# A change to a kernel

A Trainium2 kernel in raw Bass. Each change is traced through the code before it is run; then its result is given, and at the end why.

## The inputs

From the reference program:

~~~python
D_MODEL = 1024
BATCH = 1
SEQ = 1024
DEPTH = 2
GRID_W = 64
Q_BLOCK = 128
HEAD_DIM = 64
EPS = 1e-6
ROPE_THETA = 10000.0
A_HEADS = 8
A_KV_HEADS = 2
A_GROUPS = A_HEADS // A_KV_HEADS
A_Q = A_HEADS * HEAD_DIM
A_KV = A_KV_HEADS * HEAD_DIM
A_OUT = A_Q
B_HEADS = 8
B_NOPE = 64
B_ROPE = 32
B_V = 64
B_Q_LORA = 256
B_KV_LORA = 128
B_OUT = B_HEADS * B_V
C_HEADS = 16
C_KV_HEADS = 4
C_GROUPS = C_HEADS // C_KV_HEADS
C_Q = C_HEADS * HEAD_DIM
C_KV = C_KV_HEADS * HEAD_DIM
WINDOW = 128
EVEN_IN = A_Q + 2 * A_KV + A_OUT + B_Q_LORA + B_KV_LORA + B_ROPE + B_OUT
EVEN_MIX = A_OUT + B_OUT
ODD_IN = C_Q + 2 * C_KV + C_Q
ODD_MIX = C_Q
N_EVEN = (DEPTH + 1) // 2
N_ODD = DEPTH // 2
DEPTH_2 = 1
CHUNK = 64
D_MIX = D_MODEL
D_LRU = D_MIX // 2
LRU_BLOCKS = 8
LRU_BLOCK = D_LRU // LRU_BLOCKS
CONV_WIDTH = 4
LRU_C = 8.0
GLA_HEADS = 4
GLA_DV = (D_MIX - D_LRU) // GLA_HEADS
GLA_DK = GLA_DV // 2
GLA_K = GLA_HEADS * GLA_DK
GLA_V = GLA_HEADS * GLA_DV
GATE_RANK = 16
GATE_TAU = 16.0
def setup_inputs(seed=0):
    out = dict(first_inputs(seed))
    for name, value in second_inputs(seed + 1).items():
        if name != "x":
            out[name + "_2"] = value
    return out
def setup_inputs(seed=0):
    import zlib
    import numpy as np
    out = dict(_drawn_inputs(seed))
    spreads = {}
    factors = {'norm_w': 8.0,
     'a_q_norm': 8.0,
     'a_k_norm': 8.0,
     'b_q_lora_norm': 8.0,
     'b_kv_lora_norm': 8.0,
     'c_sink': 8.0,
     'norm1_2': 2.899,
     'lru_ba_2': 36.326,
     'lru_bi_2': 32.542,
     'gla_b_alpha_2': 8.0,
     'gla_norm_2': 6.818,
     'norm2_2': 4.29,
     'final_norm_2': 7.767,
     'conv_b_2': 3.217}
    for name, (base, spread) in spreads.items():
        noise = np.random.default_rng([zlib.crc32(name.encode()), seed]).standard_normal(out[name].shape)
        drawn = base * np.exp(spread * noise) if base else spread * noise
        out[name] = __import__('jax').numpy.asarray(drawn.astype(out[name].dtype))
    for name, factor in factors.items():
        out[name] = (out[name] * factor).astype(out[name].dtype)
    return out
~~~

## The kernel

This version passes the check below. Parts that the changes do not touch are left out, as marked.

~~~python
from contextlib import ExitStack
import numpy as np
import concourse.bass as bass
from concourse import mybir
F32 = mybir.dt.float32
F32R = mybir.dt.float32r
ALU = mybir.AluOpType
ACT = mybir.ActivationFunctionType
AX_X = mybir.AxisListType.X
P = 128
SEQ = 1024
DM = 1024
TT = SEQ // P
DT = DM // P
HALF = 512
HD = 64
EPS = 1e-6
GRID_W = 64
# ... lines 19 to 33 left out
def shape_constants():
# ... lines 35 to 51 left out
    row, col = tok // GRID_W, tok % GRID_W
# ... lines 53 to 55 left out
    at = angles(tok, B_ROPE)
# ... lines 57 to 65 left out
    at, where = 0, {}
# ... lines 67 to 73 left out
    def up(self, *key, by=1):
        self.n += by
        self.values[key] = self.n
        return self.sem, by
    def landed(self, *key):
        return self.up(*key, by=16)
    def at(self, *key):
        return self.sem, (1 if self.known is None else self.known[key])
# ... lines 82 to 88 left out
    def up(self, *key):
        return self.chain.up(self.name, *key)
    def at(self, *key):
        return self.chain.at(self.name, *key)
def rows(i, n=P):
    return slice(i * n, (i + 1) * n)
def halves(h):
    return slice(h * HALF, (h + 1) * HALF)
def build(nc, d, where, known):
# ... lines 98 to 109 left out
    ps = ctx.enter_context(nc.psum_tensor("ps", [P, 8, HALF], F32))
    def pair(b, r=slice(0, P)):
        return ps[r, b:b + 2, :].rearrange("p b n -> p (b n)")
# ... lines 113 to 115 left out
    GS = place("GS", 1.0, [P, 2, DT])
    ONEC = place("ONEC", 1.0625, [P, 1])
    CS = place("CS", 1.09375, [P, DT])
    MS, SR, RC, RC2 = (place(n, 1.125 + 0.03125 * i, [P, TT]) for i, n in enumerate(("MS", "SR", "RC", "RC2")))
# ... lines 120 to 133 left out
    SQX = place("SQX", 35, [P, 3, SEQ])
# ... lines 135 to 144 left out
    FIRST = Stage(X, SQX, HH, HL)
    LAST = Stage(place("XF", 143.5, [P, DT, SEQ]), place("SQF", 67.25, [P, 3, SEQ]), None, None)
# ... lines 147 to 172 left out
    def act_high(t):
# ... lines 174 to 180 left out
        act.activation(high[:, :, :], raw[:, :, :], ACT.Copy).then_inc(*w_high.up(t))
# ... lines 182 to 214 left out
    def act_evict(t, dst, func=ACT.Copy, scale=1.0):
        act.wait_ge(*w_used.at(t))
        act.activation(dst, pair(2 * (t % 2), slice(0, tiles[t].m)), func, scale=scale).then_inc(*ev_act.up(t))
# ... lines 218 to 257 left out
    sq_made, sq_summed = signal("sq_made"), signal("sq_summed")
    tok_summed, ms_made, sr_made, rc_made = signal("tok_summed"), signal("ms_made"), signal("sr_made"), signal("rc_made")
    spread_made, spread_turned = signal("spread_made"), signal("spread_turned")
    def act_square(n, f, buffer=None, gain=1.0, made=sq_made, summed=sq_summed, at=FIRST):
# ... lines 262 to 264 left out
        act.activation(buffer[:, f % 2, :], at.x[:, f, :], ACT.Square, scale=gain).then_inc(*made.up(n, f))
    def act_last_square(n, h, buffer=None, gain=1.0, made=sq_made, summed=sq_summed, at=FIRST):
        buffer, f = buffer or at.sq, DT - 1
        act.wait_ge(*summed.at(n, f - 2))
        act.activation(buffer[:, f % 2, halves(h)], at.x[:, f, halves(h)], ACT.Square, scale=gain).then_inc(*made.up(n, f, h))
    def dve_add_last_square(n, h, buffer=SQX, made=sq_made, summed=sq_summed):
        f = DT - 1
        dve.wait_ge(*made.at(n, f, h))
        dve.wait_ge(*summed.at(n, f - 1))
        dve.tensor_tensor(buffer[:, 2, halves(h)], buffer[:, 2, halves(h)], buffer[:, f % 2, halves(h)], ALU.add).then_inc(
            *summed.up(n, f, h))
    def dve_no_squares(n, buffer=SQX, summed=sq_summed):
        dve.memset(buffer[:, 2, :], 0.0).then_inc(*summed.up(n, -1))
    def dve_add_square(n, f, buffer=SQX, made=sq_made, summed=sq_summed):
        dve.wait_ge(*made.at(n, f))
        dve.wait_ge(*summed.at(n, f - 1))
        dve.tensor_tensor(buffer[:, 2, :], buffer[:, 2, :], buffer[:, f % 2, :], ALU.add).then_inc(*summed.up(n, f))
    def pe_stay_awake(n, bank):
        for _ in range(n):
            pe.matmul(ps[:, bank, 0:P], IDENT[:, :], IDENT[:, :], start=True, stop=True)
    def pe_token_sums(n, bank, buffer=SQX, summed=sq_summed, by_halves=True):
        if not by_halves:
            pe.wait_ge(*summed.at(n, DT - 1))
        for t in range(TT):
            if by_halves and t % 4 == 0:
                pe.wait_ge(*summed.at(n, DT - 1, t // 4))
            last = pe.matmul(ps[:, bank, t:t + 1], buffer[:, 2, rows(t)], ONEC[:, 0:1], start=True, stop=True)
        last.then_inc(*tok_summed.up(n))
    def act_root(n):
        act.wait_ge(*ms_made.at(n))
        act.activation(SR[:, :], MS[:, :], ACT.Sqrt).then_inc(*sr_made.up(n))
    def dve_inverse_root(n, sums, out):
        dve.tensor_scalar(MS[:, :], sums, 1.0 / DM, EPS, ALU.mult, ALU.add).then_inc(*ms_made.up(n))
        dve.wait_ge(*sr_made.at(n))
        dve.reciprocal(out[:, :], SR[:, :]).then_inc(*rc_made.up(n))
    def dve_spread(n, rc, at=FIRST, spot=None):
        spot = at.sq[:, 0, :] if spot is None else spot
        dve.wait_ge(*rc_made.at(n))
# ... lines 303 to 305 left out
    def pe_spread(n, at=FIRST, spot=None, bank=6):
# ... lines 307 to 313 left out
    def dve_normalize(n, gain, shift, turned=None, at=FIRST):
        dve.wait_ge(*spread_turned.at(turned or n))
        for f in range(DT + 1):
# ... lines 317 to 321 left out
            if f:
                p = f - 1
                dve.wait_ge(*n_high.at(n, p))
                dve.scalar_tensor_tensor(at.low[:, p, :], T1[:, p % 2, :], shift[:, p:p + 1] if shift is not None else 0.0,
                                         at.high[:, p, :].bitcast(F32), ALU.add, ALU.subtract).then_inc(*n_low.up(n, p))
# ... lines 327 to 334 left out
    def act_split_mix(n, mix):
        for f in range(DT):
            act.activation(HH[:, f, :], mix(f), ACT.Copy).then_inc(*m_high.up(n, f))
# ... lines 338 to 341 left out
    def dve_last_residual(t, gate=None, at=FIRST):
        f = DT - 1
        dve.wait_ge(*w_used.at(t))
        for h in range(2):
            dve.scalar_tensor_tensor(at.x[:, f, halves(h)], ps[:, 2 * (t % 2) + h, :], gate[:, f:f + 1] if gate is not None else 1.0,
                                     at.x[:, f, halves(h)], ALU.mult, ALU.add).then_inc(*(ev_dve.up(t) if h else ev_dve.up(t, 0)))
    def dve_residual(t, f, gate=None, at=FIRST):
        dve.wait_ge(*w_used.at(t))
        dve.scalar_tensor_tensor(at.x[:, f, :], pair(2 * (t % 2)), gate[:, f:f + 1] if gate is not None else 1.0, at.x[:, f, :],
                                 ALU.mult, ALU.add).then_inc(*ev_dve.up(t))
# ... lines 352 to 378 left out
    col, packs = {}, []
# ... lines 380 to 389 left out
        col[name] = COLB[:, r0 + j:r0 + j + 1]
# ... lines 391 to 401 left out
    def sp_mod_rows(n):
# ... lines 403 to 405 left out
        sp.dma_start(MKW[:, n % 2, :], d["ada_w"][layer, rows(k), part * DM:(part + 1) * DM]).then_inc(*mk_loaded[n % 2].landed(n))
    def dve_mod_rows(n):
# ... lines 408 to 410 left out
        if k:
            dve.wait_ge(*mk_used.at(n - 1))
            dve.scalar_tensor_tensor(MKA[:, :], w, c, MKA[:, :], ALU.mult, ALU.add).then_inc(*mk_used.up(n))
# ... lines 414 to 424 left out
    def dve_mod_part(m):
# ... lines 426 to 428 left out
        dve.tensor_tensor(MOD[:, c], ps[:, 6, 0:DT], col["ada_b"][:, c], ALU.add).then_inc(*mod_made.up("part", m))
# ... lines 430 to 432 left out
    def dve_mod_gain(layer):
        dve.scalar_tensor_tensor(GS[:, layer, :], MOD[:, 24 * layer + 8:24 * layer + 16], 1.0,
                                 col["norm_w"][:, 8 * layer:8 * layer + 8], ALU.add, ALU.mult).then_inc(
            *mod_made.up(layer, "gain"))
        dve.wait_ge(*mod_made.at(layer, "gain"))
    def sp_start():
# ... lines 439 to 445 left out
        for k in range(DT):
            if k >= 4:
                sp.wait_ge(*awk_used.at(k - 4))
            sp.dma_start(AWK[:, k % 4, :], d["ada_w"][0, rows(k), 0:2 * DM]).then_inc(*awk_loaded[k % 4].landed(k))
# ... lines 450 to 473 left out
    def act_start():
        for t in range(TT):
# ... lines 476 to 479 left out
            if t == 2:
                act.wait_ge(*cols_copied.at())
                act.activation(CS[:, :], col["c"], ACT.Silu).then_inc(*cs_made.up())
        act_root(0)
        for f in range(DT):
            act.wait_ge(*x_turned.at(f))
            act.activation(X[:, f, :], pair(2 * (f % 2)), ACT.Copy).then_inc(*x_copied.up(f))
    def dve_start():
# ... lines 488 to 494 left out
        for k in range(DT):
# ... lines 496 to 501 left out
            elif k < DT - 1:
                dve.scalar_tensor_tensor(ACK[:, :], w, c, ACK[:, :], ALU.mult, ALU.add).then_inc(*awk_used.up(k))
            else:
                for half in range(2):
                    n = slice(half * DM, (half + 1) * DM)
                    dve.scalar_tensor_tensor(ACK[:, n], w[:, n], c, ACK[:, n], ALU.mult, ALU.add).then_inc(
# ... lines 508 to 517 left out
        dve.tensor_tensor(MOD[:, 0:16], ps[:, 4, 0:16], col["ada_b"][:, 0:16], ALU.add).then_inc(*mod_made.up(0, "sum", "first"))
        dve.wait_ge(*mod_made.at(0, "sum", "first"))
        dve_mod_gain(0)
    def dve_modulate():
        for f in range(DT + 1):
            if f < DT and f % 2:
# ... lines 524 to 526 left out
                dve.tensor_scalar(T1[:, f % 2, :], XN[:, f, :], GS[:, 0, f:f + 1], MOD[:, f:f + 1], ALU.mult,
                                  ALU.add).then_inc(*n_scaled.up(0, f))
# ... lines 529 to 533 left out
    def act_modulate():
        act.wait_ge(*mod_made.at(0, "gain"))
        for f in range(DT):
            if f % 2 == 0:
                if f >= 2:
                    act.wait_ge(*n_low.at(0, f - 2))
                act.activation(T1[:, 0, :], XN[:, f, :], ACT.Identity, bias=MOD[:, f:f + 1],
                               scale=GS[:, 0, f:f + 1]).then_inc(*act_scaled.up(f))
# ... lines 542 to 544 left out
            act.activation(HH[:, f, :], T1[:, f % 2, :], ACT.Copy).then_inc(*n_high.up(0, f))
# ... lines 546 to 590 left out
    def act_rope_copy(t, r, gain, rows_=slice(0, P), square=True, G=None):
        g = (G if G is not None else RG0)[rows_, (r + 1) % 2, :]
        act.wait_ge(*w_used.at(t))
        if not square:
            act.activation(g, pair(2 * (t % 2), rows_), ACT.Copy, scale=gain).then_inc(*ev_act.up(t))
            return
        act.activation(g, pair(2 * (t % 2), rows_), ACT.Copy, scale=gain).then_inc(*rope_copied.up(r))
# ... lines 598 to 613 left out
    def dve_rope_norm(r):
        ms, sr, rc = (SMR[:, j, :] for j in range(3))
        dve.tensor_scalar(ms, ps[:, 4, 0:2 * TT], 1.0 / HD, EPS, ALU.mult, ALU.add).then_inc(*rope_ms.up(r))
        dve.wait_ge(*rope_sr.at(r))
        dve.reciprocal(rc, sr).then_inc(*rope_rc.up(r))
# ... lines 619 to 621 left out
    def act_rope_root(r):
        act.wait_ge(*rope_ms.at(r))
        act.activation(SMR[:, 1, :], SMR[:, 0, :], ACT.Sqrt).then_inc(*rope_sr.up(r))
    def dve_rope_add(r, dst, cos, sin, rows_=slice(0, P)):
# ... lines 626 to 629 left out
        dve.tensor_tensor(dst, t2, g, ALU.add).then_inc(*rope_added.up(r))
# ... lines 631 to 682 left out
    def act_latent(c):
        t = EVEN_LAT[c]
        act.wait_ge(*w_used.at(t))
        act.activation(LAT[:, c, :], pair(2 * (t % 2)), ACT.Copy).then_inc(*lat_copied.up(c))
        act.activation(SQ2[:, c, :], pair(2 * (t % 2)), ACT.Square).then_inc(*ev_act.up(t))
    def act_latent_roots():
        for n in range(2):
            act.wait_ge(*lat_ms.at(n))
            act.activation(SML[:, n, 1, :], SML[:, n, 0, :], ACT.Sqrt).then_inc(*lat_sr.up(n))
    def act_latent_highs():
        for j, hi in enumerate((CQH[:, 0, :], CQH[:, 1, :], CKH[:, 0, :])):
            act.wait_ge(*lat_scaled.at(j))
            act.activation(hi, LAT[:, j, :], ACT.Copy).then_inc(*lat_high.up(j))
    def act_even_proj():
# ... lines 697 to 699 left out
        for j, t in enumerate(EVEN_PROJ):
# ... lines 701 to 708 left out
            elif j == 12:
                act.activation(KRS[0:32, :], KRR[0:32, :], ACT.Copy).then_inc(*krs_high.up(0))
                act.activation(KRS[32:64, :], KRR[0:32, :], ACT.Copy).then_inc(*krs_high.up(1))
# ... lines 712 to 738 left out
    def dve_latent_sums():
# ... lines 740 to 742 left out
        dve.tensor_tensor(S1[:, :], ps[:, 4, 0:TT], S1[:, :], ALU.add).then_inc(*lat_ms.up("both"))
        dve.wait_ge(*lat_ms.at("both"))
        dve.tensor_scalar(SML[:, 0, 0, :], S1[:, :], 1.0 / B_QL, EPS, ALU.mult, ALU.add).then_inc(*lat_ms.up(0))
        dve.wait_ge(*lat_summed.at(2))
        dve.tensor_scalar(SML[:, 1, 0, :], ps[:, 6, 0:TT], 1.0 / B_KVL, EPS, ALU.mult, ALU.add).then_inc(*lat_ms.up(1))
        for n in range(2):
            dve.wait_ge(*lat_sr.at(n))
            dve.reciprocal(SML[:, n, 2, :], SML[:, n, 1, :]).then_inc(*lat_rc.up(n))
# ... lines 751 to 764 left out
    def dve_even_proj():
        dve_modulate()
        dve.tensor_scalar(QKG[:, 0:4], col["a_q_norm"].to_broadcast([P, 4]), HD ** -0.5, None, ALU.mult)
        dve.tensor_copy(QKG[:, 4:5], col["a_k_norm"]).then_inc(*qk_gains.up())
# ... lines 769 to 853 left out
    def act_query(D, h, piece):
        g, base = D.tag, (h % 2) * HD
        if piece < 2:
            if h >= 2 and piece == 0:
                act.wait_ge(*s_done.at(g, 8 * (h - 2) + 7))
            act.activation(D.QD1[h % 2][rows(piece, HD), :], D.q(h), ACT.Copy).then_inc(*q_high.up(g, h, piece))
        elif piece == 2:
            act.activation(D.KS[h % 2][base:base + HD, :], KN[base:base + HD, h // 2, :], ACT.Copy).then_inc(*k_high.up(g, h))
        else:
            src, at = QR[rows(h % 4, 32), h // 4, :], rope_parts_of(h)[piece - 3]
            act.activation(D.QRS[h % 2][at:at + 32, :], src, ACT.Copy).then_inc(*r_high.up(g, h, piece - 3))
# ... lines 865 to 936 left out
    def dve_dense(D):
        g = D.tag
        for s in range(N + 6):
# ... lines 940 to 952 left out
            if 3 <= s < N + 2 and s % 2 == 1:
# ... lines 954 to 958 left out
                dve.reciprocal(RI[:, c], RS[:, c]).then_inc(*ri_done.up(g, pg))
            if s >= 7 and s % 2 == 1:
# ... lines 961 to 969 left out
                dve.tensor_tensor(D.O2[o, pg % 2, :], ps[0:HD, 6 + pg % 2, 0:2 * P], D.OT[o, pg % 2, :],
                                  ALU.add).then_inc(*o2_done.up(g, pg))
    def act_dense(D, beside=None):
        g = D.tag
        for s in range(N + 6):
            c = slice(s % 4, s % 4 + 1)
            if 2 <= s < N + 2:
# ... lines 977 to 979 left out
                for j in range(2):
                    act.wait_ge(*t_done.at(g, p, j))
                    act.activation(D.PTH[p // 2 % 2][:, 4 * j:4 * j + 4, rows(p % 2)],
                                   ps[:, 4 + j, :].rearrange("p (k n) -> p k n", k=4), ACT.Copy).then_inc(*h_out.up(g, p, j))
# ... lines 984 to 989 left out
            if s >= 6 and s % 2 == 0:
# ... lines 991 to 994 left out
                act.activation(D.OT[rows(pg // 4 % 2, HD), pg % 2, :], ps[HD:P, 6 + pg % 2, 0:2 * P],
                               ACT.Copy).then_inc(*ot_done.up(g, pg))
# ... lines 997 to 1038 left out
    def act_a_key(g):
# ... lines 1040 to 1042 left out
        act.activation(A.KS[g][rows(g, HD), :], QKA[rows(g, HD), 4, :], ACT.Copy).then_inc(*k_high.up("A", g))
# ... lines 1044 to 1047 left out
    def act_attention_a():
        def beside(s):
            if s in (16, 18):
                act_high(B_PROJ[(s - 16) // 2])
            elif s == 20:
                act.wait_ge(*uv_in.at())
                act.activation(UVH[:, :], UV[:, :], ACT.Copy).then_inc(*uv_high.up())
# ... lines 1055 to 1109 left out
    def act_b_proj():
        for i, t in enumerate(B_PROJ):
# ... lines 1112 to 1125 left out
            if VB_AFTER <= i < VB_AFTER + 4:
                for v in range(2 * (i - VB_AFTER), 2 * (i - VB_AFTER) + 2):
                    act.wait_ge(*vb_done.at(v))
                    act.activation(VB[:, v, :], ps[:, 4 + v % 2, :], ACT.Copy).then_inc(*vb_copied.up(v))
# ... lines 1130 to 1138 left out
    def dve_b_proj():
        for piece in range(3):
            rest_query(dve, B, 0, piece)
        for r in range(2):
# ... lines 1143 to 1149 left out
            dve.tensor_tensor(dst, BT2[:, :], g, ALU.add).then_inc(*rope_added.up(f"B{r}"))
# ... lines 1151 to 1199 left out
    def dve_even_out():
# ... lines 1201 to 1210 left out
        dve.wait_ge(*tok_summed.at(1))
# ... lines 1212 to 1245 left out
    def act_odd_proj():
        act_two_tiles(ODD_PROJ[0])
        act_normalize(1, MOD[:, 24:32])
        act.activation(SP8[:, 0, :], col["lambda"], ACT.Abs).then_inc(*soft.up("abs"))
        act.wait_ge(*soft.at("abs"))
        act.activation(SP8[:, 1, :], SP8[:, 0, :], ACT.Exp, scale=-1.0).then_inc(*soft.up("exp"))
# ... lines 1252 to 1284 left out
    def dve_odd_proj():
# ... lines 1286 to 1288 left out
        dve.tensor_scalar(SP8[:, 2, :], SP8[:, 1, :], 2.0, None, ALU.add).then_inc(*soft.up("two"))
        dve.wait_ge(*soft.at("two"))
        dve.reciprocal(SP8[:, 3, :], SP8[:, 2, :]).then_inc(*soft.up("over"))
# ... lines 1292 to 1297 left out
        for k in range(terms - 1, -1, -1):
# ... lines 1299 to 1301 left out
            dve.tensor_scalar(SP8[:, 6, :], SP8[:, 6, :], 1.0 / (2 * k + 1), None, ALU.add).then_inc(*soft.up("sum", k))
# ... lines 1303 to 1306 left out
        dve.scalar_tensor_tensor(SP8[:, 7, :], SP8[:, 6, :], 2.0, SP8[:, 7, :], ALU.mult, ALU.add).then_inc(*soft.up("plus"))
# ... lines 1308 to 1439 left out
    def dve_c_inverse(g):
# ... lines 1441 to 1443 left out
        dve.reciprocal(C_RI[:, g % 2, :], C_RS[:, g % 2, :]).then_inc(*c_inverse.up(g))
# ... lines 1445 to 1452 left out
    def dve_c_add(g):
# ... lines 1454 to 1456 left out
        for e in range(2):
            high, low = (x.rearrange("p (t e n) -> p e t n", t=2, e=2)[:, e]
                         for x in (ps[0:HD, 6, :], C_OT[0:HD, :]))
            last = dve.tensor_tensor(C_O2[g % 2][rows(e, HD), :].rearrange("p (t n) -> p t n", t=2), high, low, ALU.add)
# ... lines 1461 to 1475 left out
    def act_c_keys(i):
        base = (i % 2) * HD
        for r in range(2):
            act.activation(C_KH[rows(r, HD), i, :], KC[base:base + HD, i // 2, :], ACT.Copy).then_inc(*c_key_high.up(i, r))
    def act_c_query(t):
# ... lines 1481 to 1484 left out
        act.activation(C_QH[t % 4][:, :], QC[:, t, :], ACT.Copy).then_inc(*c_query_high.up(t))
    def act_c_sinks(i):
# ... lines 1487 to 1489 left out
        act.activation(C_SB[:, :, WIN:WIN + 1], NSINK[:, 4 * i:4 * i + 4].unsqueeze(2), ACT.Copy).then_inc(*c_sink.up(i))
    def act_c_raise(u, j):
# ... lines 1492 to 1497 left out
        act.activation(C_PR[:, hd, c0:WIN + 1], C_SB[:, hd, c0:WIN + 1], ACT.Exp, bias=C_NM[:, g % 2, hd:hd + 1], scale=-1.0,
                       accum_out=C_RS[:, g % 2, hd:hd + 1]).then_inc(*c_raised.up(u, j))
    def act_c_high(u):
# ... lines 1501 to 1504 left out
        act.activation(high, turned, ACT.Copy).then_inc(*c_high.up(u))
    def act_c_move(g):
        act.wait_ge(*c_summed.at(g))
        act.activation(C_OT[0:HD, :], ps[HD:P, 6, :], ACT.Copy).then_inc(*c_moved.up(g))
# ... lines 1509 to 1605 left out
    def pe_odd_out():
        pe_stay_awake(7, 0)
        pe.wait_ge(*c_added.at(NG - 1))
        pe_stay_awake(9, 2 * (ODD_OUT[0] % 2))
        for f, t in enumerate(ODD_OUT):
            pe_tile(t, HH, HL, made=(lambda k: m_low.at(1, k)) if f == 0 else None)
        pe_stay_awake(8, 4)
        pe_token_sums(2, 4)
        pe_token_sums("gained", 5, SQG, sg_summed)
        pe_stay_awake(5, 0)
        pe_spread("gained")
        pe_stay_awake(3, 0)
        pe_spread(2, spot=SQX[:, 1, :], bank=4)
        pe_stay_awake(6, 0)
    def act_odd_out():
        act.wait_ge(*c_mixed.at(NG - 1))
        act_split_mix(1, mix_of)
        def gained(f, h=None):
            gain = col["final_norm"][:, f:f + 1]
            if h is None:
                act_square("gained", f, SQG, gain, sg_made, sg_summed)
            else:
                act_last_square("gained", h, SQG, gain, sg_made, sg_summed)
        act_out_tiles(ODD_OUT, 2, gained)
        act_root("gained")
        act_root(2)
# ... lines 1632 to 1635 left out
    def dve_odd_out():
# ... lines 1637 to 1640 left out
        dve.tensor_tensor(GAINS[:, :], col["final_norm"], col["norm1"], ALU.mult).then_inc(*gains_made.up())
        dve.wait_ge(*x_back.at(1))
        for f, t in enumerate(ODD_OUT[:-1]):
            dve_residual(t, f, MOD[:, 40:48])
            dve_add_square(2, f)
            dve_add_square("gained", f, SQG, sg_made, sg_summed)
        dve_last_residual(ODD_OUT[-1], MOD[:, 40:48])
        for h in range(2):
            dve_add_last_square(2, h)
            dve_add_last_square("gained", h, SQG, sg_made, sg_summed)
        dve_second_clear()
        dve.wait_ge(*tok_summed.at("gained"))
        dve.tensor_scalar(RC2[:, :], ps[:, 4, 0:TT], EPS / DM, EPS * EPS, ALU.mult, ALU.add).then_inc(*rc_squared.up())
        dve.wait_ge(*rc_squared.at())
        dve.scalar_tensor_tensor(MS[:, :], ps[:, 5, 0:TT], 1.0 / DM, RC2[:, :], ALU.mult, ALU.add).then_inc(*ms_made.up("gained"))
        dve.wait_ge(*sr_made.at("gained"))
        dve.reciprocal(RC2[:, :], SR[:, :]).then_inc(*rc_made.up("gained"))
        dve_spread("gained", RC2)
        dve_inverse_root(2, ps[:, 4, 0:TT], RC)
        dve_spread(2, RC, spot=SQX[:, 1, :])
# ... lines 1661 to 1678 left out
    lru_conv, lru_ix, lru_sq, lru_x, lru_h = signal("lru_dve").steps("conv", "ix", "sq", "x", "h")
# ... lines 1680 to 1685 left out
    o_sq, o_sr = signal("o_act").steps("sq", "sr")
# ... lines 1687 to 1703 left out
    def pe_recurrent(t):
# ... lines 1705 to 1711 left out
        for m in range(2):
            for h in range(2):
                last = pe.matmul(ps[:, 4 + 2 * m + h, :], BD[:, t, m, :], CV[:, halves(h)], start=True, stop=True)
        last.then_inc(*lru_mm.up(t))
    def pe_log_gates():
# ... lines 1717 to 1719 left out
        for f in range(2):
            for h in range(2):
                last = pe.matmul(ps[:, 4 + 2 * f + h, :], WAL[:, rows(f)], ZT[:, halves(h)], start=True, stop=True)
# ... lines 1723 to 1757 left out
    def pe_output_sums(hd):
        pe.wait_ge(*o_sq.at(hd))
        pe.wait_ge(*o_moved.at(hd))
        for t in range(TT):
            last = pe.matmul(ps[:, 4 + 2 * (hd % 2), t:t + 1], OS[hd % 2][:, rows(t)], ONEC[:, 0:1], start=True, stop=True)
# ... lines 1763 to 1789 left out
    def act_recurrent(t):
# ... lines 1791 to 1793 left out
        act.activation(RG[:, :], pair(4), ACT.Sigmoid, bias=col["lru_ba"][:, t:t + 1]).then_inc(*lru_r.up(t))
        if t:
            act.wait_ge(*lru_h.at(t - 1))
        act.activation(IG[:, :], pair(6), ACT.Sigmoid, bias=col["lru_bi"][:, t:t + 1]).then_inc(*lru_i.up(t))
        act.wait_ge(*lru_r.at(t))
        act.activation(AG[:, :], RG[:, :], ACT.Exp, scale=NSP[:, 0, t:t + 1])
        act.activation(E2[:, :], RG[:, :], ACT.Exp, scale=NSP[:, 1, t:t + 1]).then_inc(*lru_e.up(t))
        act.wait_ge(*lru_e.at(t))
        act.activation(RG[:, :], RG[:, :], ACT.Tanh, scale=NSP[:, 2, t:t + 1]).then_inc(*lru_th.up(t))
    def act_recurrent_root(t):
        act.wait_ge(*lru_sq.at(t))
        act.activation(RG[:, :], E2[:, :], ACT.Sqrt).then_inc(*lru_rt.up(t))
    def act_log_gates():
        for f in range(2):
            act.wait_ge(*gla_mm.at(f))
            act.activation(LA[f][:, :], pair(4 + 2 * f), ACT.Identity, bias=col["b_alpha"][:, f:f + 1]).then_inc(*gla_z.up(f))
    def act_log_sigmoid(f):
# ... lines 1811 to 1813 left out
        act.activation(T3[f][:, :], T3[f][:, :], ACT.Exp, scale=-1.0).then_inc(*gla_exp.up(f))
        act.wait_ge(*gla_exp.at(f))
        act.activation(T3[f][:, :], T3[f][:, :], ACT.Ln, bias=1.0).then_inc(*gla_ln.up(f))
    def act_decay(f):
        act.wait_ge(*gla_left.at(f))
        end = BC[:, :].rearrange("p (c t) -> p c t", t=CHUNK)[:, :, CHUNK - 1:CHUNK]
        act.activation(DEC[:, f, :].unsqueeze(2), end, ACT.Exp, scale=1.0 / GATE_TAU).then_inc(*gla_dec.up(f))
        act.activation(T3[f][:, :], T3[f][:, :], ACT.Exp, scale=1.0 / GATE_TAU).then_inc(*gla_decay.up(f))
    def act_values(f):
        act.wait_ge(*v_turned.at(f))
        act.activation(VT[:, :, rows(f)], pair(4 + 2 * (f % 2)).rearrange("p (t n) -> p t n", t=TT),
                       ACT.Copy).then_inc(*v_copied.up(f))
# ... lines 1826 to 1830 left out
    def act_output_root(hd):
        act.wait_ge(*o_ms.at(hd))
        act.activation(SM[:, hd % 2, 1, :], SM[:, hd % 2, 0, :], ACT.Sqrt).then_inc(*o_sr.up(hd))
    def act_mix_high(f):
        act.wait_ge(*gate_mixed.at(f))
        act.activation(HM[:, f, :], MIX[:, f, :], ACT.Copy).then_inc(*m_high.up(2, f))
    def act_scale():
        act.wait_ge(*spread_turned.at(2))
        act.activation(SCALE, pair(4), ACT.Copy).then_inc(*scale_copied.up())
    def act_second_proj():
        act_two_tiles(S_PROJ[0])
        act_normalize(2, None, {3: act_scale})
        for j, t in enumerate(S_PROJ):
# ... lines 1844 to 1886 left out
            elif j < 13:
                act.wait_ge(*lru_conv.at(3, 0))
                act_evict(t, QG[:, j - 11, :], scale=Q_SCALE)
# ... lines 1890 to 1899 left out
    def dve_conv(t):
        w = col["conv_w"]
# ... lines 1902 to 1904 left out
        dve.tensor_scalar(CV[:, :], LX[:, t % 2, 3:SEQ + 3], w[:, 12 + t:13 + t], col["conv_b"][:, t:t + 1], ALU.mult,
                          ALU.add).then_inc(*lru_conv.up(t, 3))
        for j in range(2, -1, -1):
            dve.wait_ge(*lru_conv.at(t, j + 1))
            dve.scalar_tensor_tensor(CV[:, :], LX[:, t % 2, j:SEQ + j], w[:, 4 * j + t:4 * j + t + 1], CV[:, :], ALU.mult,
                                     ALU.add).then_inc(*lru_conv.up(t, j))
    def dve_recurrent(t):
# ... lines 1912 to 1916 left out
        dve.scalar_tensor_tensor(E2[:, :], E2[:, :], 1.0, RG[:, :], ALU.add, ALU.mult).then_inc(*lru_sq.up(t))
    def dve_scan(t):
# ... lines 1919 to 1921 left out
        dve.tensor_tensor_scan(MIX[:, t, :], AG[:, :], IG[:, :], 0.0, ALU.mult, ALU.add).then_inc(*lru_h.up(t))
    def dve_decay(f):
# ... lines 1924 to 1928 left out
        dve.tensor_tensor_scan(BC[:, :], INS[:, :], LA[f][:, :], 0.0, ALU.mult, ALU.add).then_inc(*gla_bc.up(f))
# ... lines 1930 to 1941 left out
    def dve_state(c):
        for f in range(2):
# ... lines 1944 to 1946 left out
            for h in range(2):
                hr, bank = rows(h, HD), 4 + 2 * (c % 2) + f
                if c:
                    last = dve.scalar_tensor_tensor(SS[hr, f, c, :], SS[hr, f, c - 1, :], DEC[hr, f, c:c + 1],
                                                    ps[hr, bank, rows(h)], ALU.mult, ALU.add)
# ... lines 1952 to 1954 left out
    def dve_output_move(hd):
        dve.wait_ge(*o_sq.at(hd))
        dve.tensor_scalar(MIX[:, 4 + hd, :], pair(4 + 2 * (hd % 2)), col["gla_norm"], None, ALU.mult).then_inc(*o_moved.up(hd))
    def dve_output_norm(hd):
        small = SM[:, hd % 2, :, :]
        dve.wait_ge(*o_sums.at(hd))
        dve.tensor_scalar(small[:, 0, :], ps[:, 4 + 2 * (hd % 2), 0:TT], 1.0 / P, EPS, ALU.mult, ALU.add).then_inc(*o_ms.up(hd))
        dve.wait_ge(*o_sr.at(hd))
        dve.reciprocal(small[:, 2, :], small[:, 1, :]).then_inc(*o_rc.up(hd))
# ... lines 1964 to 1981 left out
    def dve_second_proj():
# ... lines 1983 to 1989 left out
        for f in range(DT):
            dve.scalar_tensor_tensor(X[:, f, :], X[:, f, :], col["final_norm"][:, f:f + 1], SCALE, ALU.mult,
# ... lines 1992 to 2022 left out
    def sp_second_out():
# ... lines 2024 to 2026 left out
        sp.dma_start(LAST.x[:, 0:2, :], d["spill"][:, 0:2, :]).then_inc(*x_first.landed())
        sp.dma_start(LAST.x[:, 2:DT, :], d["spill"][:, 2:DT, :]).then_inc(*x_back.landed(2))
        for t in S_OUT[2:]:
            sp_weights(t)
    def pe_second_out():
        for f, t in enumerate(S_OUT):
            pe_tile(t, HM, LM, made=(lambda k: m_low.at(2, k)) if f == 0 else None)
        pe_stay_awake(8, 4)
        pe_token_sums(3, 4, LAST.sq)
        pe_stay_awake(5, 5)
        pe_spread(3, LAST)
        pe_stay_awake(13, 0)
    def act_second_out():
# ... lines 2040 to 2043 left out
        act_out_tiles(S_OUT, 3, more, at=LAST)
        act_root(3)
# ... lines 2046 to 2049 left out
    def dve_second_out():
        dve_no_squares(3, LAST.sq)
        for f, t in enumerate(S_OUT):
# ... lines 2053 to 2058 left out
            dve_residual(t, f, at=LAST)
            dve_add_square(3, f, LAST.sq)
        dve_last_residual(t, at=LAST)
        for h in range(2):
            dve_add_last_square(3, h, LAST.sq)
        dve.wait_ge(*tok_summed.at(3))
        dve_inverse_root(3, ps[:, 4, 0:TT], RC)
        dve_spread(3, RC, LAST)
    NPAIR, NPROD, RING, HK, NPLAIN = D_FF // P, 7, 6, DT // 2, 2
# ... lines 2068 to 2080 left out
    OW = place("OW", 131.5, [P, DM])
# ... lines 2082 to 2089 left out
    a_high, a_low, y_done, y_added = signal("a_high"), signal("a_low"), signal("y_done"), signal("y_added")
    LAST_Y, N1, N2 = NPAIR - 2, halves(0), halves(1)
# ... lines 2092 to 2095 left out
    W_SUMS = {M5: ((0, 0), (0, 1), ALU.add), M2: ((1, 0), (1, 1), ALU.add), M1: ((0, 0), (1, 1), ALU.add),
              M7: ((0, 1), (1, 1), ALU.subtract), M6: ((1, 0), (0, 0), ALU.subtract)}
    W_PLAIN = {M3: (0, 0), M4: (1, 1)}
    H_SUMS = {M3: ((0, 1), (1, 1), ALU.subtract), M4: ((1, 0), (0, 0), ALU.subtract), M1: ((0, 0), (1, 1), ALU.add),
              M6: ((0, 0), (0, 1), ALU.add), M7: ((1, 0), (1, 1), ALU.add)}
# ... lines 2101 to 2134 left out
    def act_weight_high(j, o):
# ... lines 2136 to 2144 left out
        act.activation(WSH[:, q % RING, :, :], src, ACT.Copy).then_inc(*ws_high.up(q))
# ... lines 2146 to 2150 left out
    def dve_block(f):
        c, i = divmod(f, HK)
        dve.scalar_tensor_tensor(RAW[c][:, :, i, :], LAST.x[:, f, :].rearrange("p (n t) -> p n t", n=2), col["norm2"][:, f:f + 1],
                                 ps[:, 6:8, :], ALU.mult, ALU.mult).then_inc(*b_raw.up(f))
    def act_block_high(f):
        c, i = divmod(f, HK)
        act.wait_ge(*b_raw.at(f))
        act.activation(HC[c][:, :, 0, i, :], RAW[c][:, :, i, :], ACT.Copy).then_inc(*b_high.up("block", f))
# ... lines 2159 to 2173 left out
    def act_operand_high(o):
        if o in (M4, M1):
            act.wait_ge(*ws_used.at(at_use(NPLAIN - 1, 3)))
        for i, c in enumerate(CHUNKS):
            act.wait_ge(*b_sum.at(o, i))
            act.activation(OPERAND[o][:, 0, c, :], BR[o][:, c, :], ACT.Copy).then_inc(*b_high.up(o, i))
# ... lines 2180 to 2223 left out
    def pe_ffn_out(j, n, first=True, last=True):
# ... lines 2225 to 2228 left out
        for m, (w, x) in enumerate(((owh, ah), (owl, ah), (owh, al))):
            if n == 0 and m == 2:
                pe.wait_ge(*a_low.at(j, last_half(j)))
            for h in range(2):
                done = pe.matmul(ps[:, 4 + 2 * (n % 2) + h, :], w[:, rows(n)], x[:, halves(h)], start=(first and m == 0),
                                 stop=(last and m == 2))
        return done
    def pe_y_free(r, n):
        if n >= 2:
            pe.wait_ge(*y_added.at(r, n - 2))
        elif r:
            pe.wait_ge(*y_added.at(r - 1, n + DT - 2))
    def pe_y(r, n):
        pe_y_free(r, n)
        pe_ffn_out(r, n).then_inc(*y_done.up(r, n))
    def pe_ffn():
# ... lines 2245 to 2256 left out
        for j in range(NPLAIN, NPAIR):
            for o in range(NPROD):
                pe_product(j, o)
                if j <= LAST_Y and 1 <= o <= 4:
                    pe_y(j - 1, 2 * o - 2)
                    pe_y(j - 1, 2 * o - 1)
        r = LAST_Y
# ... lines 2264 to 2266 left out
        for n in range(DT):
# ... lines 2268 to 2270 left out
            pe_ffn_out(r + 1, n, first=False).then_inc(*y_done.up(r, n))
# ... lines 2272 to 2276 left out
    def act_a_high(j, h):
        act.wait_ge(*product_made.at(j, h))
        if 1 <= j < NPAIR - 1:
            act.wait_ge(*y_done.at(j - 1, DT - 1))
        act.activation(buffers(j)[0][:, halves(h)], CU[:, halves(h)], ACT.Copy).then_inc(*a_high.up(j, h))
    def act_copy_products(j, o):
        act.wait_ge(*ws_used.at(at_use(j, o)))
        for i, dst in enumerate({M3: (CG[:, N2], CU[:, N2]), M5: (CG[:, N1],), M2: (CU[:, N1],)}[o]):
            act.wait_ge(*(product_made if o == M5 or i == 0 and o == M3 else a_low).at(j - 1, last_half(j - 1)))
            act.activation(dst, ps[:, BANK[o], :], ACT.Copy).then_inc(*m_copied.up(j, o, i))
    def act_out_high(j):
# ... lines 2288 to 2290 left out
        elif j:
            act.wait_ge(*y_done.at(j - 1, DT - 1))
        act.activation(buffers(j)[2][:, :], OW[:, :], ACT.Copy).then_inc(*ow_high.up(j))
# ... lines 2294 to 2298 left out
    def act_silu_half(j, h):
        act.wait_ge(*m_added.at(j, "3+5" if h else "gate"))
        act.activation(CG[:, halves(h)], CG[:, halves(h)], ACT.Silu).then_inc(*silu_made.up(j, h))
# ... lines 2302 to 2377 left out
    def dve_add(j, name, after, dst, a, b, op=ALU.add, copied=None, waits=()):
# ... lines 2379 to 2385 left out
        bank = [ps[:, b, :] for b in range(4)]
# ... lines 2387 to 2397 left out
            dve_add(j, "value", M1, CU[:, N2], CU[:, N2], bank[BANK[M1]], waits=("3-2+6",))
            dve_product(j, 1)
        elif o == M7:
            dve_add(j, "gate", M7, CG[:, N1], CG[:, N1], bank[BANK[M7]], waits=("1+4-5",))
            dve_a_low(j, 1)
            dve_product(j, 0)
            dve_a_low(j, 0)
    def dve_product(j, h):
        if j < NPLAIN:
            dve.wait_ge(*silu_made.at(j))
            dve.wait_ge(*ws_used.at(at_use(j, 3)))
            dve.tensor_tensor(CU[:, halves(h)], ps[:, 2 + h, :], CG[:, halves(h)], ALU.mult).then_inc(*product_made.up(j, h))
        else:
            dve.wait_ge(*silu_made.at(j, h))
            dve.wait_ge(*m_added.at(j, ("2+4", "value")[h]))
            dve.tensor_tensor(CU[:, halves(h)], CU[:, halves(h)], CG[:, halves(h)], ALU.mult).then_inc(*product_made.up(j, h))
    def dve_a_low(j, h):
        dve.wait_ge(*a_high.at(j, h))
        dve.tensor_tensor(buffers(j)[1][:, halves(h)], CU[:, halves(h)], buffers(j)[0][:, halves(h)].bitcast(F32),
                          ALU.subtract).then_inc(*a_low.up(j, h))
    def dve_y(r, n):
        dve.wait_ge(*y_done.at(r, n))
        dve.tensor_tensor(LAST.x[:, n, :], pair(4 + 2 * (n % 2)), LAST.x[:, n, :], ALU.add).then_inc(*y_added.up(r, n))
    def dve_ffn():
        dve.wait_ge(*spread_turned.at(3))
        for f in range(DT + 1):
            if f < DT:
                dve_block(f)
            if f:
                dve_block_low(f - 1)
        dve_operand_sum(M3)
        dve_operand_sum(M4)
        dve_operand_low(M3)
        for j in range(NPLAIN):
            if j:
                dve_operand_sum(M1)
                for n in range(DT):
                    dve_y(j - 1, n)
                    if n == 1:
                        dve_operand_sum(M6)
                    elif n == 3:
                        dve_operand_low(M6)
            dve_product(j, 0)
            dve_product(j, 1)
            dve_a_low(j, 0)
            dve_a_low(j, 1)
        dve_operand_low(M4)
        for j in range(NPLAIN, NPAIR):
            for o in range(1, NPROD):
                dve_after(j, o)
                if j <= LAST_Y and o <= 4:
                    dve_y(j - 1, 2 * o - 2)
                    dve_y(j - 1, 2 * o - 1)
                if j == NPLAIN:
                    if o == M5:
                        dve_operand_low(M1)
                    elif o == M2:
# ... lines 2455 to 2466 stand in the diff
    x_gained, out_act = signal("end_act").steps("gained", "out")
    out_dve = signal("out_dve")
    PAIRS = (0, 2, 6, 4)
    def out_scaled(t):
        return (out_act if t % 2 else out_dve).at(t)
    def sp_end():
        out_rows = d["out"][0].rearrange("(t p) n -> t p n", p=P)
        for t in range(TT):
            sp.wait_ge(*out_scaled(t))
# ... lines 2476 to 2517 stand in the diff
        sp_b_proj()
        sp_even_out()
        sp_odd_proj()
        sp_odd_out()
        sp_second_proj()
        sp_second_out()
        sp_ffn()
        sp_end()
    def tensor_engine():
        pe_start()
        pe_even_proj()
        pe_attention_a()
        pe_b_proj()
        pe_attention_b()
        pe_even_out()
        pe_odd_proj()
        pe_attention_c()
        pe_odd_out()
        pe_second_proj()
        pe_second_out()
        pe_ffn()
        pe_end()
    def scalar_engine():
        act_start()
        act_even_proj()
        act_attention_a()
        act_b_proj()
        act_attention_b()
        act_even_out()
        act_odd_proj()
        act_attention_c()
        act_odd_out()
        act_second_proj()
        act_second_out()
        act_ffn()
        act_end()
    def vector_engine():
        dve_start()
        dve_even_proj()
        dve_attention_a()
        dve_b_proj()
        dve_attention_b()
        dve_even_out()
        dve_odd_proj()
        dve_attention_c()
        dve_odd_out()
        dve_second_proj()
        dve_second_out()
        dve_ffn()
        dve_end()
    def gpsimd_engine():
        pool_even_proj()
        pool_attention_a()
        pool_b_proj()
        pool_attention_b()
        pool_even_out()
        pool_odd_proj()
# ... lines 2575 to 2591 left out
def kernel(**inputs):
# ... lines 2593 to 2597 left out
    def program(known):
        nc = bacc.Bacc("TRN2", target_bir_lowering=False, num_devices=1)
        d = {name: nc.dram_tensor(f"in_{name}", a.shape, F32, kind="ExternalInput").ap() for name, a in arrays.items()}
        d["out"] = nc.dram_tensor("out_x", (1, SEQ, DM), F32, kind="ExternalOutput").ap()
# ... lines 2602 to 2607 left out
~~~

## The check

Each version is built for the chip and then run in the instruction-level simulator with its race detector on. The run must end, and the outputs must be finite and agree with the reference within bounds. A version can fail by a data race, a semaphore race, a deadlock, NaN or inf, wrong values, a read of memory that it has not written, or a refusal by the build. The simulator fills memory that was never written with NaN and refuses most reads of bytes that still belong to an earlier tile. The race detector takes semaphore waits and drains, with what follows from them, as order. Queue order serves between TensorE's matmuls and transposes, except in the row-tile case below; on another engine it does not order a compute instruction's write after an earlier compute instruction's read, whatever the distance. It also counts as data races, when nothing orders them, two engines on one PSUM bank and 32-partition quadrant, reads included; two matmuls from different row tiles of one tiling mode into one bank and quadrant; and two Pool instructions in which different Q7 cores both read or both write the same 16 partitions, the cores being counted from each operand's start partition. A wait on an engine's compute instruction covers its earlier compute instructions. Most reads of SBUF or PSUM bytes last written under another tensor's name are refused, padding included.

## Change 1, to the kernel above

~~~diff
--- before.py
+++ after.py
@@ -2455,12 +2455,17 @@
                         dve_operand_sum(M7)
                     elif o == M6:
                         dve_operand_low(M7)
-        for n in range(DT):
+        for n in range(DT - 1):
             dve_y(LAST_Y, n)
             if n == 0:
                 dve_no_squares(4, LAST.sq)
             else:
                 dve_add_square(4, n - 1, LAST.sq)
+        dve_add_square(4, DT - 2, LAST.sq)
+        dve.wait_ge(*y_done.at(LAST_Y, DT - 1))
+        for h in range(2):
+            dve.tensor_tensor(LAST.x[:, DT - 1, halves(h)], ps[:, 6 + h, :], LAST.x[:, DT - 1, halves(h)], ALU.add).then_inc(
+                *(y_added.up(LAST_Y, DT - 1) if h else y_added.up(LAST_Y, DT - 1, 0)))
     OUT = place("OUT", 3, [P, TT, DM])
     XG = place("XG", 175.5, [P, DT, SEQ])
     stored, out_turned = signal("stored"), signal("out_turned")
@@ -2476,42 +2481,73 @@
             sp.dma_start(out_rows[t], OUT[:, t, :]).then_inc(*stored.landed(t))
         sp.wait_ge(*stored.at(TT - 1))
     def pe_end_turn(t, f):
-        pe.wait_ge(*x_gained.at(f))
+        pe.wait_ge(*(x_gained.at(f, t // 4) if f == DT - 1 else x_gained.at(f)))
         return pe.transpose(pair(PAIRS[t % 4])[:, rows(f)], XG[:, f, rows(t)], IDENT[:, :])
+    def pe_end_sums(h):
+        pe.wait_ge(*sq_summed.at(4, DT - 1, h))
+        for t in range(4 * h, 4 * h + 4):
+            last = pe.matmul(ps[:, 4, t:t + 1], LAST.sq[:, 2, rows(t)], ONEC[:, 0:1], start=True, stop=True)
+        last.then_inc(*tok_summed.up(4, h))
     def pe_end():
         pe.wait_ge(*y_added.at(LAST_Y, DT - 2))
-        pe_stay_awake(10, 5)
+        pe_stay_awake(9, 5)
+        pe_end_sums(0)
         for t in range(2):
             pe_end_turn(t, DT - 1).then_inc(*out_turned.up(t))
-        pe_token_sums(4, 4, LAST.sq, by_halves=False)
+        pe_end_sums(1)
         for t in range(2, TT):
             if t == 2:
                 pe.wait_ge(*y_added.at(LAST_Y, DT - 1))
             elif t == 3:
-                pe.wait_ge(*ms_made.at(4))
+                pe.wait_ge(*ms_made.at(4, 1))
             else:
                 pe.wait_ge(*out_scaled(t - 4))
             for f in range(DT):
                 last = pe_end_turn(t, f)
             last.then_inc(*out_turned.up(t))
+    def act_end_root(h):
+        act.wait_ge(*ms_made.at(4, h))
+        act.activation(SR[:, 4 * h:4 * h + 4], MS[:, 4 * h:4 * h + 4], ACT.Sqrt).then_inc(*sr_made.up(4, h))
     def act_end():
-        for f in range(DT):
+        for f in range(DT - 1):
             act.wait_ge(*y_added.at(LAST_Y, f))
             act_square(4, f, at=LAST)
             act.activation(XG[:, f, :], LAST.x[:, f, :], ACT.Copy, scale=col["final2"][:, f:f + 1]).then_inc(*x_gained.up(f))
-        act_root(4)
-        act.wait_ge(*rc_made.at(4))
+        f = DT - 1
+        for h in range(2):
+            act.wait_ge(*(y_added.at(LAST_Y, f) if h else y_added.at(LAST_Y, f, 0)))
+            act_last_square(4, h, at=LAST)
+            act.activation(XG[:, f, halves(h)], LAST.x[:, f, halves(h)], ACT.Copy, scale=col["final2"][:, f:f + 1]).then_inc(
+                *x_gained.up(f, h))
+        act_end_root(0)
         for t in range(1, TT, 2):
+            act.wait_ge(*rc_made.at(4, t // 4))
             act.wait_ge(*out_turned.at(t))
             act.activation(OUT[:, t, :], pair(PAIRS[t % 4]), ACT.Copy, scale=RC[:, t:t + 1]).then_inc(*out_act.up(t))
+            if t == 1:
+                act_end_root(1)
+    def dve_end_mean(h):
+        dve.wait_ge(*tok_summed.at(4, h))
+        dve.tensor_scalar(MS[:, 4 * h:4 * h + 4], ps[:, 4, 4 * h:4 * h + 4], 1.0 / DM, EPS, ALU.mult, ALU.add).then_inc(
+            *ms_made.up(4, h))
+    def dve_end_inverse(h):
+        dve.wait_ge(*sr_made.at(4, h))
+        dve.reciprocal(RC[:, 4 * h:4 * h + 4], SR[:, 4 * h:4 * h + 4]).then_inc(*rc_made.up(4, h))
+        dve.wait_ge(*rc_made.at(4, h))
+    def dve_end_out(t):
+        dve.wait_ge(*out_turned.at(t))
+        dve.tensor_scalar(OUT[:, t, :], pair(PAIRS[t % 4]), RC[:, t:t + 1], None, ALU.mult).then_inc(*out_dve.up(t))
     def dve_end():
-        dve_add_square(4, DT - 1, LAST.sq)
-        dve.wait_ge(*tok_summed.at(4))
-        dve_inverse_root(4, ps[:, 4, 0:TT], RC)
-        dve.wait_ge(*rc_made.at(4))
-        for t in range(0, TT, 2):
-            dve.wait_ge(*out_turned.at(t))
-            dve.tensor_scalar(OUT[:, t, :], pair(PAIRS[t % 4]), RC[:, t:t + 1], None, ALU.mult).then_inc(*out_dve.up(t))
+        for h in range(2):
+            dve_add_last_square(4, h, LAST.sq)
+        dve_end_mean(0)
+        dve_end_inverse(0)
+        dve_end_out(0)
+        dve_end_mean(1)
+        dve_end_out(2)
+        dve_end_inverse(1)
+        dve_end_out(4)
+        dve_end_out(6)
     def sync_engine():
         sp_start()
         sp_even_proj()
~~~

### Trace

1. The hunks, in order.
- `dve_ffn` tail: the loop stops at n = 6, `dve_add_square(4, 6)` follows, and the last residual add is split into halves reading `ps[:, 6 + h, :]`. Keys: `y_added(LAST_Y, 7, 0)` and `y_added(LAST_Y, 7)`.
- `pe_end_turn`: for f = 7 it waits on `x_gained(7, t // 4)`.
- New `pe_end_sums(h)`: four matmuls into bank 4, columns 4h..4h+3, then `tok_summed(4, h)`.
- `pe_end`: 9 warm-up matmuls in bank 5, sums(0), turns 0 and 1, sums(1); t = 3 waits on `ms_made(4, 1)`.
- New `act_end_root(h)`: `MS` to `SR` by column halves.
- `act_end`: f = 7 is done in halves; `rc_made(4, t // 4)` is awaited per tile; root(1) comes after t = 1.
- New `dve_end_mean`, `dve_end_inverse`, `dve_end_out`; `dve_end` is reordered.

2. Bank map. `PAIRS = (0, 2, 6, 4)` and `pair(b)` covers banks b, b+1. Tiles 0 and 4 use banks 0-1, tiles 1 and 5 banks 2-3, tiles 2 and 6 banks 6-7, tiles 3 and 7 banks 4-5. `dve_y(r, n)` reads `pair(4 + 2 * (n % 2))`: n = 6 reads banks 4-5, n = 7 banks 6-7. The new `ps[:, 6 + h, :]` matches n = 7, with halves(h) 512 columns wide, one bank each.

3. Tail of `dve_ffn`: can it block? The loop gives n = 0: y(0), clear with `sq_summed(4, -1)`; n = 1: y(1), add(0); n = 6: y(6), add(5). Then add(6) waits on `sq_made(4, 6)`. ScalarE makes that after `y_added(LAST_Y, 6)`, which VectorE has already issued. The inner waits of `act_square` (lines 262-264) are left out. `y_done(LAST_Y, 7)` comes from `pe_ffn`, whose lines 2264-2276 are partly left out; add(6) has only moved ahead of y(7), and its printed producers need nothing from TensorE past `y_done(LAST_Y, 6)`. No cycle appears here.

4. Halved residual. Half h is written by VectorE with the key `(7, 0)` or `(7)`. `act_end` waits on the matching key before `act_last_square` and the `XG` copy read `LAST.x[:, 7, halves(h)]`. Half 0 is read while VectorE writes half 1; those are disjoint SBUF columns.

5. Square buffers. `act_last_square` writes `buffer[:, 1, halves(h)]` after `summed.at(4, 5)`, the last reader of slot 1. `dve_add_last_square` waits on `made(4, 7, h)` and `summed(4, 6)`, then raises `summed(4, 7, h)`. `pe_end_sums(h)` waits on that key and reads `LAST.sq[:, 2, rows(t)]`: t = 0..3 is columns 0-511, t = 4..7 is 512-1023. Each read has its writer ordered ahead of it. `buffer or at.sq` with `buffer=None` yields `LAST.sq`.

6. `XG` turns. For f = 7, t = 0 reads columns 0-127 under `x_gained(7, 0)`; t = 4 reads 512-639 under `x_gained(7, 1)`. No wait on the removed key `x_gained(7)` remains in printed code. The tile-2 turns write banks 6-7 after `y_added(LAST_Y, 7)`, the second half add, which covers both reads.

7. Bank 4 at `pe_end_sums(0)`. Its earlier reader is `dve_y(LAST_Y, 6)`; `pe.wait_ge(*y_added.at(LAST_Y, DT - 2))` closes that, for the bank-5 warm-ups too.

8. Bank 4 at `pe_end_sums(1)` against `dve_end_mean(0)`. The read is `dve.tensor_scalar(MS[:, 0:4], ps[:, 4, 0:4], ...)`, guarded by `tok_summed(4, 0)` only. The writes are four matmuls into `ps[:, 4, 4:5]` to `ps[:, 4, 7:8]`, all 128 partitions. Does any wait put the read before those writes? TensorE's waits between sums(0) and sums(1) are `x_gained(7, 0)` twice and `sq_summed(4, 7, 1)`.
- VectorE's stream is add_last(0), add_last(1), mean(0). `sq_summed(4, 7, 1)` is raised by add_last(1), one instruction before mean(0), so it does not cover mean(0).
- `x_gained(7, 0)` is raised by ScalarE before `act_end_root(0)`, the first place ScalarE waits on `ms_made(4, 0)`. It carries no knowledge of mean(0).
- The reverse order would need mean(0) to wait on `tok_summed(4, 1)`; it waits on `(4, 0)`.
- `ms_made` is first awaited by TensorE at t == 3, after sums(1).

So the VectorE read and the TensorE writes into bank 4 are unordered in both directions. The columns differ (0-3 against 4-7), but the Trainium skill, page "PSUM — Partial Sum Buffer", states that two engines on the same bank and quadrant collide even at different addresses, and the check counts exactly this as a data race. All four quadrants overlap. The removed code had one `tok_summed(4)` after all eight matmuls, which kept the two apart.

9. Could a shared counter order them anyway? The body of `signal` is left out. Even with one counter per engine, the value for `sq_summed(4, 7, 1)` is reached at add_last(1), before mean(0) is issued, so the gap of step 8 stays.

10. The written bits. Every sum matmul has `start=True`; that clears bits over the bank, not data, per the same page. Columns 0-3 keep their sums, so values alone would hold.

11. Remaining bank-4 accesses. `dve_end_mean(1)` waits on `tok_summed(4, 1)`; tile 3 writes banks 4-5 after `ms_made(4, 1)`, which covers both means. Tile 7 waits on `out_scaled(3)`. These close.

12. Deadlock run. TensorE: sums(0), turns 0 and 1, sums(1). VectorE: mean(0); ScalarE root(0); VectorE inverse(0), out(0) on `out_turned(0)`. ScalarE out(1) needs `rc_made(4, 0)` and `out_turned(1)`, then root(1) needs `ms_made(4, 1)`. VectorE mean(1) needs only `tok_summed(4, 1)`. out(2) needs turn 2, gated by `y_added(LAST_Y, 7)`. inverse(1) needs root(1), met. Turn 4 waits on out(0), turn 5 on out(1), turn 6 on out(2), turn 7 on out(3), which needs turn 3, gated by mean(1). out(4), out(5), out(6), out(7) follow. Every wait has a producer that can run.

13. `RC`, `SR`, `MS`. Tiles 0-3 read `RC[:, 0:4]` after `rc_made(4, 0)`; tiles 4-7 read `RC[:, 4:8]` after `rc_made(4, 1)`; `dve_end_inverse` ends with a wait on its own key, which orders VectorE's pointer-scalar reads. inverse(1) writes columns 4-7 while ScalarE may read column 3: disjoint bytes. Keys rise in increasing order per signal. Each new VectorE instruction has at most one PSUM input, and no memory is added.

14. Output copies. out(0) reads banks 0-1 on VectorE, out(1) banks 2-3 on ScalarE, out(2) banks 6-7, out(3) banks 4-5 after turn 3, itself after mean(1). No two engines share a bank unordered here.

15. Weighing. One fault is found: step 8, `dve_end_mean(0)` reading bank 4 with no order against the matmuls of `pe_end_sums(1)`. The missing order holds on every schedule, since the detector goes by waits. The two accesses are also released at nearly the same moment, after add_last(1). No build refusal, deadlock or unwritten read precedes it in the printed lines. The forecast is a data race by PSUM bank conflict on bank 4.

Verdict before the run: it fails with a data race (chance of passing: 6 in 100).

### Result

The version failed with a data race.

~~~text
PsumBankConflict: PSUM bank conflict (core 0): PE WRITE(ps) and the earlier DVE READ(ps) both use PSUM bank 4, partitions 0-31, and nothing orders them: the earlier instruction is DVE instruction #1960 and engine PE is only synchronized with DVE instructions through #1959.
Prior Instruction I-22439 : DVE TensorScalarPtr wait:S[tok_summed]>=5 out=[dt.float32@MS_55_set:[[8, 128], [1, 4]]] in=[dt.float32@ps_set+2048:[[4096, 128], [1, 4]], 0.0009765625, 0.000001] op0=AluOpType.mult reverse0=False op1=AluOpType.add reverse1=False apply_transpose=False is_tensor_scalar_addr=False is_scalar_tensor_tensor=False is_tensor_tensor_scan=False negate_second_output=False  update:S[ms_made]++1
Current Instruction I-14429 :  PE Matmult wait:S[sq_summed]>=40 out=[dt.float32@ps_set+2052:[[4096, 128], [1, 1]]] in=[dt.float32@ONEC_53_set:[[1, 128], [1, 1]], dt.float32@SQF_86_set+2560:[[3072, 128], [1, 128]]] start_tensor_calc=True stop_tensor_calc=True tile_size=(128, 128) tile_position=(0, 0) 
~~~

## Trying a fix

Step 8 found this fault. DVE #1960, reading `ps_set+2048`, is `dve_end_mean(0)` at bank 4, column 0. The PE write to `ps_set+2052`, column 4, is the t = 4 matmul of `pe_end_sums(1)`. Its wait `sq_summed>=40` reaches only #1959. Separate banks keep the halves free of each other.

~~~diff
--- before.py
+++ after.py
@@ -2487,5 +2487,5 @@
         pe.wait_ge(*sq_summed.at(4, DT - 1, h))
         for t in range(4 * h, 4 * h + 4):
-            last = pe.matmul(ps[:, 4, t:t + 1], LAST.sq[:, 2, rows(t)], ONEC[:, 0:1], start=True, stop=True)
+            last = pe.matmul(ps[:, 4 + h, t:t + 1], LAST.sq[:, 2, rows(t)], ONEC[:, 0:1], start=True, stop=True)
         last.then_inc(*tok_summed.up(4, h))
     def pe_end():
@@ -2529,5 +2529,5 @@
     def dve_end_mean(h):
         dve.wait_ge(*tok_summed.at(4, h))
-        dve.tensor_scalar(MS[:, 4 * h:4 * h + 4], ps[:, 4, 4 * h:4 * h + 4], 1.0 / DM, EPS, ALU.mult, ALU.add).then_inc(
+        dve.tensor_scalar(MS[:, 4 * h:4 * h + 4], ps[:, 4 + h, 4 * h:4 * h + 4], 1.0 / DM, EPS, ALU.mult, ALU.add).then_inc(
             *ms_made.up(4, h))
     def dve_end_inverse(h):
~~~

The second sums move to bank 5, so mean(0) alone uses bank 4. Bank 5 was last read by the n = 6 add, which `y_added(LAST_Y, DT - 2)` covers, and its warm-ups are TensorE's own. Mean(1) follows `tok_summed(4, 1)`, and tile 3 enters banks 4-5 only after `ms_made(4, 1)`. No wait, count or memory is added. The remaining risk is a second fault in left-out lines, and it looks small. Chance of passing: 91 in 100.

The patched version passed the check.

The run passes with both edits in: the half-1 sums and their reader now use bank 5, which cures the fault without adding a wait, and the split, with its early half-0 mean, is kept in full. The run confirms that no second fault shows in the simulator, the left-out lines included; the patched version was not run on a chip.

## Why change 1 failed

The rule comes from the check and from the Trainium skill, page "PSUM — Partial Sum Buffer": two engines on one bank and quadrant collide even at disjoint columns. A chip would be harmed when they overlap, by `PSUM_COLLISION` and wrong reads. Before the change, one `tok_summed` increment followed all eight matmuls, so the reader started after the last write.

The trace in hindsight. The forecast was right, and step 8 decided it: it named the pair that the message reports and the gap of one VectorE instruction. Step 3 rested on the left-out waits of `act_square` and part of `pe_ffn`; step 9 on the left-out body of `signal`. The message bears out step 9: `tok_summed`, `sq_summed` and `ms_made` are separate semaphores, and the order that TensorE has stops one instruction short of the mean. The patched version keeps every wait unchanged and passes, which settles steps 3 and 12 in the simulator. The trace named no second fault, and none showed.

To carry over. When a PSUM result is split into halves so that the reader starts early, check whether the later matmuls write the bank that the first half's reader is using. Disjoint columns do not separate two engines; a different bank, a different quadrant or a wait does.
